# Order of the last attention residual chunk and the first sparse top-k on VectorE

A Trainium2 kernel in raw Bass, reviewed for correctness before it was run.

## The reference

~~~python
import math
import jax, jax.numpy as jnp
from jax import lax
import numpy as np
D_MODEL = 1024
BATCH = 1
SEQ = 512
DEPTH = 2
SB_HEADS = 8
SB_HEAD_DIM = 64
SB_WIDTH = SB_HEADS * SB_HEAD_DIM
DIFF_HEADS = 4
DIFF_QK_DIM = 64
DIFF_V_DIM = 2 * DIFF_QK_DIM
DIFF_QK_WIDTH = DIFF_HEADS * 2 * DIFF_QK_DIM
DIFF_V_WIDTH = DIFF_HEADS * DIFF_V_DIM
ROPE_THETA = 500000.0
ROT_DIM = DIFF_QK_DIM // 4
Q_BLOCK = 128
IN_COLS = 3 * SB_WIDTH + 2 * DIFF_QK_WIDTH + DIFF_V_WIDTH + 2 * D_MODEL
PEER_HEADS = 8
PEER_N_KEYS = 128
PEER_N_EXPERTS = PEER_N_KEYS * PEER_N_KEYS
PEER_TOPK = 16
PEER_QUERY_DIM = 256
PEER_HALF_DIM = PEER_QUERY_DIM // 2
PEER_CHUNK = 128
NORM_EPS = 1e-6
kernel_name = "hybrid_sb_diffattn_peer_adaln"
def rmsnorm(x, g):
    xf = x.astype(jnp.float32)
    y = xf * lax.rsqrt(jnp.mean(xf * xf, axis=-1, keepdims=True) + NORM_EPS)
    return (y * g.astype(jnp.float32)).astype(x.dtype)
def rope_tables(seq_len):
    pos = jnp.arange(seq_len, dtype=jnp.float32)
    inv_freq = 1.0 / (ROPE_THETA ** (jnp.arange(0, ROT_DIM, 2, dtype=jnp.float32) / ROT_DIM))
    ang = pos[:, None] * inv_freq[None, :]
    return jnp.cos(ang), jnp.sin(ang)
def partial_rope(t, cos, sin):
    tf = t.astype(jnp.float32)
    half = ROT_DIM // 2
    t1 = tf[..., :half]
    t2 = tf[..., half:ROT_DIM]
    rot = jnp.concatenate([t1 * cos - t2 * sin, t2 * cos + t1 * sin], axis=-1)
    return jnp.concatenate([rot, tf[..., ROT_DIM:]], axis=-1).astype(t.dtype)
def stick_breaking_attention(q, k, v):
    B, H, S, d = q.shape
    nb = S // Q_BLOCK
    qb = q.reshape(B, H, nb, Q_BLOCK, d).transpose(2, 0, 1, 3, 4)
    kf = k.astype(jnp.float32)
    vf = v.astype(jnp.float32)
    key_pos = jnp.arange(S)
    scale = 1.0 / math.sqrt(d)
    def block(args):
        qi, i = args
        z = jnp.einsum('bhqd,bhkd->bhqk', qi.astype(jnp.float32), kf) * scale
        q_pos = i * Q_BLOCK + jnp.arange(Q_BLOCK)
        mask = key_pos[None, :] < q_pos[:, None]
        log_fail = jnp.where(mask, jax.nn.log_sigmoid(-z), 0.0)
        after = lax.cumsum(log_fail, axis=3, reverse=True) - log_fail
        w = jnp.where(mask, jnp.exp(jax.nn.log_sigmoid(z) + after), 0.0)
        return jnp.einsum('bhqk,bhkd->bhqd', w, vf)
    out = lax.map(block, (qb, jnp.arange(nb)))
    return out.transpose(1, 2, 0, 3, 4).reshape(B, H, S, d).astype(v.dtype)
def diff_attention(q, k, v, lam):
    B, H, _, S, d = q.shape
    dv = v.shape[-1]
    nb = S // Q_BLOCK
    qb = q.reshape(B, H, 2, nb, Q_BLOCK, d).transpose(3, 0, 1, 2, 4, 5)
    kf = k.astype(jnp.float32)
    vf = v.astype(jnp.float32)
    key_pos = jnp.arange(S)
    scale = 1.0 / math.sqrt(d)
    def block(args):
        qi, i = args
        s = jnp.einsum('bhcqd,bhckd->bhcqk', qi.astype(jnp.float32), kf) * scale
        q_pos = i * Q_BLOCK + jnp.arange(Q_BLOCK)
        mask = key_pos[None, :] <= q_pos[:, None]
        p = jax.nn.softmax(jnp.where(mask, s, -jnp.inf), axis=-1)
        w = p[:, :, 0] - lam * p[:, :, 1]
        return jnp.einsum('bhqk,bhkd->bhqd', w, vf)
    out = lax.map(block, (qb, jnp.arange(nb)))
    return out.transpose(1, 2, 0, 3, 4).reshape(B, H, S, dv).astype(v.dtype)
def token_mixer(h, w_in, gate_b, lam_params, subln_g, w_b_sb, w_b_diff, w_out, cos, sin, lam_init):
    B, S, _ = h.shape
    proj = h @ w_in
    sizes = [SB_WIDTH, SB_WIDTH, SB_WIDTH, DIFF_QK_WIDTH, DIFF_QK_WIDTH, DIFF_V_WIDTH, D_MODEL]
    splits = [int(s) for s in np.cumsum(sizes)]
    sb_q, sb_k, sb_v, d_q, d_k, d_v, g_sb_pre, g_diff_pre = jnp.split(proj, splits, axis=-1)
    def heads(t, n, d):
        return t.reshape(B, S, n, d).transpose(0, 2, 1, 3)
    y_sb = stick_breaking_attention(heads(sb_q, SB_HEADS, SB_HEAD_DIM),
                                    heads(sb_k, SB_HEADS, SB_HEAD_DIM),
                                    heads(sb_v, SB_HEADS, SB_HEAD_DIM))
    y_sb = y_sb.transpose(0, 2, 1, 3).reshape(B, S, SB_WIDTH)
    dq = d_q.reshape(B, S, DIFF_HEADS, 2, DIFF_QK_DIM).transpose(0, 2, 3, 1, 4)
    dk = d_k.reshape(B, S, DIFF_HEADS, 2, DIFF_QK_DIM).transpose(0, 2, 3, 1, 4)
    dq = partial_rope(dq, cos, sin)
    dk = partial_rope(dk, cos, sin)
    lp = lam_params.astype(jnp.float32)
    lam = jnp.exp(jnp.sum(lp[0] * lp[1])) - jnp.exp(jnp.sum(lp[2] * lp[3])) + lam_init
    y_diff = diff_attention(dq, dk, heads(d_v, DIFF_HEADS, DIFF_V_DIM), lam)
    y_diff = rmsnorm(y_diff, subln_g) * (1.0 - lam_init)
    y_diff = y_diff.transpose(0, 2, 1, 3).reshape(B, S, DIFF_V_WIDTH)
    g_sb = jax.nn.sigmoid(g_sb_pre + gate_b[:D_MODEL])
    g_diff = jax.nn.sigmoid(g_diff_pre + gate_b[D_MODEL:])
    merged = g_sb * (y_sb @ w_b_sb) + g_diff * (y_diff @ w_b_diff)
    return merged @ w_out
def peer_mixer(h, wq, subkeys, u, v):
    B, S, D = h.shape
    q = (h @ wq).astype(jnp.float32).reshape(B, S, PEER_HEADS, 2, PEER_HALF_DIM)
    scores = jnp.einsum('bshcd,hcnd->bshcn', q, subkeys.astype(jnp.float32))
    s_top, i_top = lax.top_k(scores, PEER_TOPK)
    cand = s_top[..., 0, :, None] + s_top[..., 1, None, :]
    cand_idx = i_top[..., 0, :, None] * PEER_N_KEYS + i_top[..., 1, None, :]
    cand = cand.reshape(B, S, PEER_HEADS, PEER_TOPK * PEER_TOPK)
    cand_idx = cand_idx.reshape(B, S, PEER_HEADS, PEER_TOPK * PEER_TOPK)
    best, pos = lax.top_k(cand, PEER_TOPK)
    expert_idx = jnp.take_along_axis(cand_idx, pos, axis=-1)
    gates = jax.nn.softmax(best, axis=-1)
    T = B * S
    E = PEER_HEADS * PEER_TOPK
    nc = T // PEER_CHUNK
    hc = h.reshape(nc, PEER_CHUNK, D)
    ic = expert_idx.reshape(nc, PEER_CHUNK, E)
    gc = gates.reshape(nc, PEER_CHUNK, E)
    def chunk(args):
        hh, ii, gg = args
        u_sel = jnp.take(u, ii, axis=0)
        a = jnp.einsum('cd,ced->ce', hh.astype(jnp.float32), u_sel.astype(jnp.float32))
        act = jax.nn.gelu(a, approximate=False) * gg
        v_sel = jnp.take(v, ii, axis=0)
        return jnp.einsum('ce,ced->cd', act, v_sel.astype(jnp.float32))
    out = lax.map(chunk, (hc, ic, gc))
    return out.reshape(B, S, D).astype(h.dtype)
def setup_inputs(seed: int = 0) -> dict:
    key = jax.random.key(seed)
    ks = jax.random.split(key, 20)
    f32 = jnp.float32
    D = D_MODEL
    nrm = lambda k, shape, s: jax.random.normal(k, shape, f32) * s
    return {
        "x": nrm(ks[0], (BATCH, SEQ, D), 1.0),
        "c": nrm(ks[1], (BATCH, D), 1.0),
        "norm1_g": 1.0 + nrm(ks[2], (DEPTH, D), 0.02),
        "norm2_g": 1.0 + nrm(ks[3], (DEPTH, D), 0.02),
        "ada_w": nrm(ks[4], (DEPTH, D, 6 * D), 0.5 * D ** -0.5),
        "ada_b": nrm(ks[5], (DEPTH, 6 * D), 0.02),
        "w_in": nrm(ks[6], (DEPTH, D, IN_COLS), D ** -0.5),
        "gate_b": nrm(ks[7], (DEPTH, 2 * D), 0.02),
        "diff_lambda": nrm(ks[8], (DEPTH, 4, DIFF_QK_DIM), 0.1),
        "diff_subln_g": 1.0 + nrm(ks[9], (DEPTH, DIFF_V_DIM), 0.02),
        "w_branch_sb": nrm(ks[10], (DEPTH, SB_WIDTH, D), SB_WIDTH ** -0.5),
        "w_branch_diff": nrm(ks[11], (DEPTH, DIFF_V_WIDTH, D), DIFF_V_WIDTH ** -0.5),
        "w_out": nrm(ks[12], (DEPTH, D, D), D ** -0.5),
        "peer_wq": nrm(ks[13], (DEPTH, D, PEER_HEADS * PEER_QUERY_DIM), D ** -0.5),
        "peer_subkeys": nrm(ks[14], (DEPTH, PEER_HEADS, 2, PEER_N_KEYS, PEER_HALF_DIM), PEER_HALF_DIM ** -0.5),
        "peer_u": nrm(ks[15], (DEPTH, PEER_N_EXPERTS, D), D ** -0.5),
        "peer_v": nrm(ks[16], (DEPTH, PEER_N_EXPERTS, D), 1.0),
        "final_g": 1.0 + nrm(ks[17], (D,), 0.02),
    }
def reference(x, c, norm1_g, norm2_g, ada_w, ada_b, w_in, gate_b, diff_lambda, diff_subln_g,
              w_branch_sb, w_branch_diff, w_out, peer_wq, peer_subkeys, peer_u, peer_v, final_g):
    S = x.shape[1]
    cos, sin = rope_tables(S)
    c_act = jax.nn.silu(c)
    for i in range(DEPTH):
        lam_init = 0.8 - 0.6 * math.exp(-0.3 * i)
        mod = c_act @ ada_w[i] + ada_b[i]
        shift1, scale1, gate1, shift2, scale2, gate2 = jnp.split(mod[:, None, :], 6, axis=-1)
        h = rmsnorm(x, norm1_g[i]) * (1.0 + scale1) + shift1
        y = token_mixer(h, w_in[i], gate_b[i], diff_lambda[i], diff_subln_g[i],
                        w_branch_sb[i], w_branch_diff[i], w_out[i], cos, sin, lam_init)
        x = x + (gate1 * y).astype(x.dtype)
        h = rmsnorm(x, norm2_g[i]) * (1.0 + scale2) + shift2
        y = peer_mixer(h, peer_wq[i], peer_subkeys[i], peer_u[i], peer_v[i])
        x = x + (gate2 * y).astype(x.dtype)
    return rmsnorm(x, final_g)
_drawn_inputs = setup_inputs
def setup_inputs(seed=0):
    import zlib
    import numpy as np
    out = dict(_drawn_inputs(seed))
    spreads = {}
    factors = {'gate_b': 4.031, 'diff_subln_g': 3.279, 'final_g': 2.872}
    for name, (base, spread) in spreads.items():
        noise = np.random.default_rng([zlib.crc32(name.encode()), seed]).standard_normal(out[name].shape)
        drawn = base * np.exp(spread * noise) if base else spread * noise
        out[name] = __import__('jax').numpy.asarray(drawn.astype(out[name].dtype))
    for name, factor in factors.items():
        out[name] = (out[name] * factor).astype(out[name].dtype)
    return out
~~~

## The kernel before

This version passed the check below.

Parts that the change does not touch are left out, as marked.

~~~python
import math
from contextlib import ExitStack
import numpy as np
import concourse.bass as bass
from concourse import mybir
F32 = mybir.dt.float32
U32 = mybir.dt.uint32
ALU = mybir.AluOpType
ACT = mybir.ActivationFunctionType
AX = mybir.AxisListType
P = 128
D = 1024
KD = D // P
SEQ = 512
CH = SEQ // P
DEPTH = 2
HD = 64
TURNS = 4
MT = D // P
N_KEYS = 128
N_EXPERTS = N_KEYS * N_KEYS
HEADS = 8
TOPK = 16
EPS = 1e-6
ROT = 16
ROPE_THETA = 500000.0
SCALE = 1.0 / math.sqrt(HD)
MOD_BLOCKS = 6 * D // 512
FIRST_BLOCKS = 4
TURN_BLOCKS = MOD_BLOCKS // TURNS
GATE1, SHIFT2, GAIN2, GATE2, SHIFT1, GAIN1 = range(6)
RING = 8
GCH = 2
UNITS = HEADS * GCH
ROWS = 2 * TOPK
DT0 = GCH * P
ND = CH - GCH
NT = ND * P
TILES = N_KEYS
HALF = TILES // 2
STREAM = 4
STREAMED = 2 * TILES
BATCH = 8
P_ACT = 3
NB = NT // BATCH
BLOCKS = 4
G_START = 302
G_BANK = [6, 4]
KEPT = 4
ENDS = [0, 8, 16, 24, 32, 40, 44, 48]
G_ROW = 161
G_END = 192
KEEP0 = 16 * 23
KEEP1 = 16 * 27
LOWEST = -3.0e38
LAM_INIT = [0.8 - 0.6 * math.exp(-0.3 * i) for i in range(DEPTH)]
IDENT, NEG_UPPER, NEG_ONES, STRICT, NEG_MASK, ROPE_PERM = range(6)
N_CONST = 6
Y_BANK = [6, 0, 6, 0]
OUT_BANK = [0, 2, 4, 0]
TR_BANK = [[4, 6, 0, 2], [0, 2, 4, 2]]
A_WQKV = 0
A_SOFT = 6144
A_W = 7168
A_QKV = 8192
A_L = 12288
A_P = 16384
A_WT = 18432
A_YN = 19456
A_ROPE = 19712
A_YSB = 20736
A_YD = 22784
A_MERGED = 24832
A_SIG = 28928
A_WOUT = 8192
A_MW = 0
A_ADAW = 24832
A_ACC = 28928
A_BIAS = 30464
A_RING = 0
A_QW = 20736
A_QST = 23040
A_OUT_TMP = 24064
A_ACT = 8192
A_SC0 = 24576
A_STREAM = 24832
A_H2 = 28928
A_Q1 = 30976
A_ONEHOT = 32512
A_TOPK = 33024
A_ADAW2 = 32256
ARENA = 34304
def build(nc, io, out):
    with ExitStack() as ctx:
        def sb(name, shape, dt=F32):
            return ctx.enter_context(nc.sbuf_tensor(name, shape, dt))
        def sem(name):
            return ctx.enter_context(nc.semaphore(name))
        ps = ctx.enter_context(nc.psum_tensor("ps", [P, 8, 512], F32))
# ... lines 100 to 147 left out
        L = part(A_L, 2, CH, SEQ)
# ... lines 149 to 213 left out
        x_dram = nc.dram_tensor("x_scratch", (P, CH, D), F32, kind="Internal").ap()
        gate_dram = nc.dram_tensor("gate_scratch", (P, NB, BATCH * HALF), F32, kind="Internal").ap()
        mod_dram = nc.dram_tensor("mod_scratch", (P, 2, D), F32, kind="Internal").ap()
        S = {n: sem(n) for n in (
# ... lines 218 to 1083 left out
        def _(dve):
# ... lines 1085 to 1262 left out
                split_picks()
                read_picks(pre[:, c, 0:2, head * TOPK:(head + 1) * TOPK])
                dve.tensor_scalar(less_t[:, head // 2 % 2, 2 * c + head % 2, :], best_t, best_t[:, 0:1], None,
                                  ALU.subtract).then_inc(S["td_done"], 1)
            def gates_dense(l, i):
                dve.wait_ge(S["exp_t_done"], BLOCKS * l + i + 1)
                park()
                dve.tensor_reduce(gsum_t, gexp_t, AX.X, ALU.add)
                dve.drain()
                dve.reciprocal(rsum_t, gsum_t)
                dve.drain()
                return dve.tensor_tensor(pre[:, :, 2, 2 * i * TOPK:2 * (i + 1) * TOPK].rearrange("p c (h k) -> p c h k", h=2),
                                         gexp_t.rearrange("p (c h) k -> p c h k", c=ND),
                                         rsum_t.rearrange("p (c h) -> p c h", c=ND).unsqueeze(3)
                                         .broadcast_to([P, ND, 2, TOPK]), ALU.mult)
            def gate_rows(l, j):
                dve.wait_ge(S["gate_exp"], UNITS * l + j + 1)
                dve.reciprocal(rsum, gsum[:, j % 2:j % 2 + 1])
                dve.drain()
                dve.wait_ge(S["gelu_done"], UNITS * l + j + 1)
                dve.scalar_tensor_tensor(coef, gel[:, j % 2, :], rsum, gexp[:, j % 2, :], ALU.mult, ALU.mult)
                dve.drain()
            def rows(l, first, end):
                for n in range(first, end):
                    block, k = n // TOPK, n % TOPK
                    row = ring[:, n % RING, :]
                    of_u = block == 0 or block % 2 == 1 and block < 2 * UNITS - 1
                    j = (block + 1) // 2 if of_u else min(block // 2 - 1, UNITS - 1) + block // (2 * UNITS - 1)
                    if k == 0 and not of_u:
                        gate_rows(l, j)
                        if j + 2 < UNITS:
                            topk(l, j + 2)
                    dve.wait_ge(row_in[n % RING], 1024 * l + 16 * (n // RING) + 16)
                    if of_u:
                        dve.tensor_tensor_reduce(row, row, h2[:, j % 2, :], 1.0, 0.0, ALU.mult, ALU.add,
                                                 dots[:, j % 2, k:k + 1]).then_inc(S["row_used"], 1)
                        if k == TOPK - 1:
                            dve.drain().then_inc(S["dots_done"], 1)
                    else:
                        total = peer_sum[:, j % 2, :]
                        dve.scalar_tensor_tensor(total, row, coef[:, k:k + 1], total,
                                                 ALU.mult, ALU.add).then_inc(S["row_used"], 1)
                        dve.drain()
            def columns(l, b):
                s = b % 2
                dve.wait_ge(S["g_done"], NB * l + b + G_START - 1)
                park()
                dve.tensor_tensor(q1[s].rearrange("p (t i) -> p t i", t=BATCH),
                                  iota[:, :].unsqueeze(1).broadcast_to([P, BATCH, P]),
                                  pqgT[:, 0, BATCH * b:BATCH * (b + 1)].unsqueeze(2).broadcast_to([P, BATCH, P]), ALU.is_equal)
                for t in range(P_ACT, BATCH):
                    n = BATCH * b + t
                    last = dve.tensor_scalar(p1[:, s, t * P:(t + 1) * P], iota[:, :], pqgT[:, 1, n:n + 1], pqgT[:, 2, n:n + 1],
                                             ALU.is_equal, ALU.mult)
                last.then_inc(S["q_done"], 1)
            def gate_batch(l, b):
                bank = G_BANK[b % 2]
                dve.wait_ge(S["g_done"], NB * l + b + G_START + 1)
                park()
                acts = act_t[:, :, BATCH * b:BATCH * (b + 1)]
                gate = ps[:, bank:bank + 2, :].rearrange("p a (t i) -> p (a t) i", t=4)[:, :, 0:HALF]
                dve.tensor_tensor(acts, acts, gate.rearrange("p t i -> p i t"), ALU.mult).then_inc(S["gm_done"], 1)
            def gate_maps(l):
                for b in range(NB):
                    columns(l, b)
                    if b >= 1:
                        gate_batch(l, b - 1)
                    rows(l, G_ROW + b, min(G_ROW + b + 1, G_END))
                gate_batch(l, NB - 1)
            def kept_batch(l, part, r):
                slot = r % KEPT
                dve.wait_ge(kept_in[slot], 32 * (NB // KEPT) * l + 16 * (NB // KEPT) * part + 16 * (r // KEPT) + 16)
                acts = act_t[:, 32 * part:32 * part + 32, BATCH * r:BATCH * (r + 1)]
                gate = kept[slot][:, part, :].rearrange("p (t i) -> p i t", t=BATCH)
                dve.tensor_tensor(acts, acts, gate, ALU.mult).then_inc(S["kept_used"], 1)
            def kept_maps(l, part, row0):
                dve.wait_ge(S["a_ev"], HALF * l + HALF // 2 + HALF // 4 * (part + 1) + 2)
                park()
                for r in range(NB):
                    kept_batch(l, part, r)
                    rows(l, row0 + r, row0 + r + 1)
            def channel_mix(l):
                dve.wait_ge(S["tr_done"], 4 * CH * l + 4 * CH)
                park()
                for hd in range(HEADS - 1):
                    rows(l, 20 * hd, 20 * hd + 10)
                    topk_dense(l, hd, 0)
                    if hd == 0:
                        topk(l, 1)
                    rows(l, 20 * hd + 10, 20 * hd + 20)
                    topk_dense(l, hd, 1)
                    if hd % 2 == 0 and hd > 0:
                        gates_dense(l, hd // 2 - 1)
                topk_dense(l, HEADS - 1, 0)
                topk_dense(l, HEADS - 1, 1)
                rows(l, 20 * (HEADS - 1), 20 * (HEADS - 1) + 8)
                gates_dense(l, BLOCKS - 1).then_inc(S["pre_done"], 1)
                rows(l, 20 * (HEADS - 1) + 8, G_ROW)
                dve.wait_ge(S["pq_ev"], ND * l + ND)
                park()
                gate_maps(l)
                rows(l, G_END, KEEP0)
                kept_maps(l, 0, KEEP0)
                rows(l, KEEP0 + NB, KEEP1)
                kept_maps(l, 1, KEEP1)
                rows(l, KEEP1 + NB, UNITS * ROWS)
            def next_norm(l, ch):
                if l < DEPTH:
                    if ch == 0:
                        norm_gain(l, 0)
                        dve.wait_ge(S["st_used"], TILES * (l - 1) + HALF + 32 + STREAM) if l > 0 else None
                    dve.wait_ge(S["sq_done"], CH * l + ch + 1)
                    inv_root_mean(rstd[:, ch:ch + 1], root0[:, ch:ch + 1], ss[:, ch:ch + 1], D)
                    norm_rows(ch, 0, h1)
                else:
                    if ch == 0:
                        dve.wait_ge(S["g_in"], 32 * DEPTH + 16)
                    dve.wait_ge(S["out_sq"], ch + 1)
                    inv_root_mean(rstd[:, ch:ch + 1], root0[:, ch:ch + 1], ss[:, ch:ch + 1], D)
                    dve.scalar_tensor_tensor(h2[:, ch, :], x[:, ch, :], rstd[:, ch:ch + 1], g_row[:, :],
                                             ALU.mult, ALU.mult).then_inc(S["out_ready"], 1)
            def add_to_x(l):
                dve.wait_ge(S["x_back"], 128 * l + 128)
                for c in range(GCH):
                    dve.tensor_tensor(peer_sum[:, c, :], peer_sum[:, c, :], mod[:, GATE2, :], ALU.mult)
                dve.drain()
                for c in range(GCH):
                    dve.tensor_tensor(x[:, c, :], x[:, c, :], peer_sum[:, c, :], ALU.add).then_inc(S["x_new"], 1)
                for c in range(GCH):
                    next_norm(l + 1, c)
                for c in range(ND):
                    if c == 0:
                        dve.wait_ge(S["v_done"], l + 1)
                    else:
                        dve.wait_ge(S["st_used"], TILES * l + TILES + STREAM)
                    dve.tensor_tensor(h1[:, GCH + c, :], ps[:, 2 * c:2 * c + 2, :].rearrange("p a n -> p (a n)"),
                                      mod[:, GATE2, :], ALU.mult)
                    dve.drain()
                    dve.tensor_tensor(x[:, GCH + c, :], x[:, GCH + c, :], h1[:, GCH + c, :], ALU.add).then_inc(S["x_new"], 1)
                dve.drain()
                for c in range(ND):
                    next_norm(l + 1, GCH + c)
            for n in range(FIRST_BLOCKS):
                if n == 0:
                    dve.wait_ge(S["bias_in"], 16)
                if n == TURN_BLOCKS:
                    dve.wait_ge(S["mod_mm"], 1)
                at, acc = 2 * n, mod_acc[:, n % TURN_BLOCKS, 0:256]
                dve.wait_ge(ada_in[at % 3], 16 * (at // 3) + 16)
                for k in range(KD):
                    last = dve.scalar_tensor_tensor(acc, ada_w[at % 3][:, k, :], c_act[:, k:k + 1],
                                                    bias_first[:, n, 0:256] if k == 0 else acc, ALU.mult, ALU.add)
                    if k < KD - 1:
                        dve.drain()
                last.then_inc(S["acc_done"], 2)
            dve.wait_ge(S["mod_mm"], FIRST_BLOCKS)
            dve.wait_ge(S["iota_ev"], 1)
            for l in range(DEPTH):
                if l == 0:
                    for ch in range(CH):
                        next_norm(0, ch)
                dve.memset(bias0, 0.0).then_inc(S["zeros_done"], 1)
                dve.wait_ge(S["small_in"], 48 * l + 48)
                for c in range(2):
                    dve.tensor_tensor(lam_prod[:, c, :], lam_raw[:, 2 * c, :], lam_raw[:, 2 * c + 1, :], ALU.mult)
                dve.drain()
                dve.tensor_reduce(lam_sum[:, :], lam_prod[:, :, :], AX.X, ALU.add).then_inc(S["lam_summed"], 1)
                dve.tensor_scalar(g_sub[:, :], g_sub[:, :], lam_rest[:, bass.ds(l, 1)], None, ALU.mult)
                dve.wait_ge(S["lam_exped"], l + 1)
                dve.tensor_tensor(neg_lam[:, :], lam_exp[:, 1:2], lam_exp[:, 0:1], ALU.subtract)
                dve.drain()
                dve.tensor_tensor(neg_lam[:, :], neg_lam[:, :], lam_init[:, bass.ds(l, 1)], ALU.subtract)
                with dve.Fori(0, TURNS) as t:
                    mix(l * TURNS + t, t)
                with dve.Fori(0, MT // 2) as m2:
                    for s in range(2):
                        m = l * MT + m2 * 2 + s
                        for b in range(2):
                            dve.wait_ge(S["sig_done"], 2 * m + b + 1)
                            dve.wait_ge(m_mm[s], 4 * (l * (MT // 2) + m2) + b + 7)
                            dve.tensor_tensor(sig[:, s, b, :], sig[:, s, b, :], ps[:, 4 * s + 2 + b, :], ALU.mult)
                        dve.drain()
                        dve.tensor_tensor(merged[:, bass.ds(m2 * 2 + s, 1), :].rearrange("p a n -> p (a n)"),
                                          sig[:, s, 0, :], sig[:, s, 1, :], ALU.add).then_inc(S["merged_done"], 1)
                dve.drain()
                norm_gain(l, 1)
                dve.drain()
                def residual(c):
                    for n in range(2):
                        cols = slice(n * 512, (n + 1) * 512)
                        dve.wait_ge(S["wo_done"], 2 * CH * l + 2 * c + n + 1)
                        dve.tensor_tensor(out_tmp, ps[:, OUT_BANK[c] + n, :], mod[:, GATE1, cols], ALU.mult)
                        dve.drain()
                        dve.tensor_tensor(x[:, c, cols], x[:, c, cols], out_tmp, ALU.add).then_inc(S["x_upd"], 1)
                        dve.drain()
                    dve.wait_ge(S["sq2_done"], CH * l + c + 1)
                    inv_root_mean(rstd[:, c:c + 1], root0[:, c:c + 1], ss[:, c:c + 1], D)
                    norm_rows(c, 1, h2)
                for c in range(CH - 1):
                    residual(c)
                dve.wait_ge(S["sc0_ev"], 2 * l + 2)
                park()
                topk(l, 0)
                residual(CH - 1)
                dve.drain()
                dve.memset(peer_sum, 0.0)
                channel_mix(l)
                add_to_x(l)
                dve.drain().then_inc(S["layer_done"], 1)
def shape_constants():
    i, j = np.arange(P)[:, None], np.arange(P)[None, :]
    const = np.zeros((P, N_CONST, P), np.float32)
    const[:, IDENT] = i == j
    const[:, NEG_UPPER] = -1.0 * (i >= j)
    const[:, NEG_ONES] = -1.0
    const[:, STRICT] = i < j
    const[:, NEG_MASK] = -1e30 * (j > i)
    half = ROT // 2
    in_head = j % HD
    const[:, ROPE_PERM] = (1.0 * ((in_head >= half) & (in_head < ROT) & (i == j - half))
                           - 1.0 * ((in_head < half) & (i == j + half)))
    inv_freq = (1.0 / (np.float32(ROPE_THETA) ** (np.arange(0, ROT, 2, dtype=np.float32) / np.float32(ROT))))
    angle = inv_freq.astype(np.float32)[:, None] * np.arange(SEQ, dtype=np.float32)[None, :]
    cos_t, sin_t = np.ones((P, SEQ), np.float32), np.zeros((P, SEQ), np.float32)
    for p in range(P):
        if p % HD < ROT:
            cos_t[p], sin_t[p] = np.cos(angle[p % half]), np.sin(angle[p % half])
    return {"const": const, "cos": cos_t, "sin": sin_t, "iota16": np.arange(TOPK, dtype=np.float32)}
def lay_out(a):
    L = DEPTH
    w_in = a["w_in"].reshape(L, KD, P, -1)
    groups = w_in[..., :6 * 512].reshape(L, KD, P, 6, TURNS, P)
    gates = w_in[..., 6 * 512:].reshape(L, KD, P, 2, MT, P)
    b_sb = a["w_branch_sb"].reshape(L, 4, P, MT, P)
    b_d = a["w_branch_diff"].reshape(L, 4, P, MT, P)
    w_m = np.concatenate([gates[:, :, :, 0], gates[:, :, :, 1], b_sb, b_d], axis=1)
    wq = a["peer_wq"].reshape(L, KD, P, 2 * HEADS, P).transpose(0, 3, 2, 1, 4)
    sub = a["peer_subkeys"].reshape(L, 2 * HEADS, N_KEYS, P).transpose(0, 1, 3, 2)[:, :, :, None, :]
    ada_w = a["ada_w"].reshape(L, KD, P, 2 * MOD_BLOCKS, 256).transpose(0, 3, 2, 1, 4).reshape(-1, P, KD, 256)
    return {
        "x": a["x"][0],
        "c": a["c"].reshape(KD, P).T,
        "norm_g": np.stack([a["norm1_g"], a["norm2_g"]], axis=1).reshape(2 * L, D),
        "ada_w": np.concatenate([ada_w, ada_w[:2 * FIRST_BLOCKS]]),
        "ada_b": np.concatenate([a["ada_b"].reshape(-1), a["ada_b"][0, :FIRST_BLOCKS * 512]])[None, :],
        "w_qkv": groups.transpose(0, 4, 3, 2, 1, 5).reshape(-1, P, KD, P),
        "w_m": w_m.transpose(0, 3, 2, 1, 4).reshape(-1, P, 24, P),
        "w_out": a["w_out"].reshape(L, KD, P, D).transpose(0, 2, 1, 3),
        "w_q": np.concatenate([wq, sub], axis=3).reshape(-1, P, KD + 1, P),
        "gate_b": a["gate_b"].reshape(L, 2 * MT, P).transpose(0, 2, 1),
        "lam": a["diff_lambda"],
        "g_sub": a["diff_subln_g"],
        "u": a["peer_u"].reshape(L * N_EXPERTS, D),
        "v": a["peer_v"].reshape(L * N_EXPERTS, D),
        "final_g": a["final_g"],
    }
def kernel(**inputs):
    import concourse.bacc as bacc
    from concourse.bass_utils import run_bass_kernel_spmd
    laid = lay_out({n: np.asarray(v) for n, v in inputs.items()})
    laid.update(shape_constants())
    nc = bacc.Bacc("TRN2", target_bir_lowering=False, num_devices=1)
    arrays, io = {}, {}
    for name, a in laid.items():
        a = np.ascontiguousarray(a)
        arrays[f"in_{name}_dram"] = a
        io[name] = nc.dram_tensor(f"in_{name}_dram", a.shape, mybir.dt.from_np(a.dtype), kind="ExternalInput").ap()
    out = nc.dram_tensor("out_dram", (1, SEQ, D), F32, kind="ExternalOutput").ap()
    build(nc, io, out)
    r = run_bass_kernel_spmd(nc, [arrays], core_ids=[0])
    return r.results[0]["out_dram"]
~~~

## The change

The attention residual and second norm are finished for all four token chunks before VectorE starts the first PEER top-k. Chunk 3 of `h2` then reaches TensorE sooner, so its transposes and the following query products can overlap `topk(l, 0)` instead of queueing behind it. The top-k keeps its own wait on `sc0_ev`, and `channel_mix` follows as before. No arithmetic changes.

~~~diff
--- before.py
+++ after.py
@@ -1459,12 +1459,12 @@
                     inv_root_mean(rstd[:, c:c + 1], root0[:, c:c + 1], ss[:, c:c + 1], D)
                     norm_rows(c, 1, h2)
                 for c in range(CH - 1):
                     residual(c)
+                residual(CH - 1)
                 dve.wait_ge(S["sc0_ev"], 2 * l + 2)
                 park()
                 topk(l, 0)
-                residual(CH - 1)
                 dve.drain()
                 dve.memset(peer_sum, 0.0)
                 channel_mix(l)
                 add_to_x(l)
~~~

## The check

The check is the build for the chip, then a run in the instruction-level simulator with its race detector on. The run must end, and the outputs must be finite and agree with the reference within bounds. The ways it can end:

A. it passes
B. a data race: two accesses to the same memory (SBUF, PSUM or DRAM) that nothing orders, a PSUM bank conflict among them
C. a semaphore race: a wait that different increments can meet, or an increment or clear that is not ordered with a wait and can change what the wait sees
D. deadlock or hang: instructions wait on each other for ever, whether the build finds the cycle, the simulator stops, or the run times out
E. NaN or inf turns up in an output or on the way
F. wrong values: finite, but they differ from the reference by more than the check allows
G. a read of memory that was never written or still holds another tile's data, or an access out of bounds
H. the build refuses the kernel: no space, an operand or instruction that the hardware rules do not allow, or a check of the builder such as low-precision accumulation
I. the chip stops the program with an error

## The review, before the run

The change moves one call on one engine. The set of instructions, increments and wait values stays the same. What can break is memory shared between `residual(CH - 1)` and `topk(l, 0)`, or a wait that relied on the old order.

**Arena overlap (the doubtful place).**
- `next_norm` writes `h2[:, ch, :]` for ch up to 3, so `h2` holds four chunks of 1024 words. With `A_H2 = 28928` it spans 28928..33024, ending exactly at `A_TOPK = 33024`.
- Chunk 3 is 32000..33024.
- `A_ONEHOT = 32512`, and the space up to `A_TOPK` is 512 words, which fits 2 x 16 x 16 for reading picks. The one-hot scratch is therefore columns 512..1023 of `h2[:, 3, :]`.

Before the change, `topk(l, 0)` used the scratch while chunk 3 of this layer's `h2` did not yet exist. `residual(3)` then wrote `h2[:, 3, :]` over dead scratch.

Every later top-k sits behind the first line of `channel_mix`, `dve.wait_ge(S["tr_done"], 4 * CH * l + 4 * CH)`. That wait says all transposes of the layer have read `h2`.

After the change, `norm_rows(3, 1, h2)` fills 32000..33024 and releases TensorE to transpose it. VectorE then enters `topk(l, 0)`, whose pick reading should write 32512..33024. The `tr_done` wait still comes only afterwards.

**Does another wait order them?**
- The one visible wait in between is `sc0_ev >= 2 * l + 2`. In the passing version VectorE met that wait before producing chunk 3. It therefore cannot depend on chunk 3's transposes.
- `park()` and drains concern VectorE's own work and cannot show that TensorE has finished reading.
- The Trainium skill's "Trainium Architecture — The Big Picture" says engines run independently and synchronise only through semaphores. The TensorE read and the VectorE write are thus unordered.
- Top-k does several operations before the one-hot write, so the transposes may finish first and the numbers may come out right. A race detector would still object. If the write wins, half the features of tokens 384..511 are corrupted.

**Supporting evidence that sparse top-k uses this region.** `read_picks` takes only a destination, so it looks like a helper shared with `topk`. `gate_maps` consumes rows 161..191 only, while sparse top-k calls fire at k == 0 of non-u blocks, such as rows 160 and 192. That keeps top-k out of the time when `q1`, starting at `A_Q1 = 30976`, is in use.

**Deadlock.** `residual(3)` waits for `wo_done` 8l+8 and `sq2_done` 4l+4. A cycle needs TensorE or ScalarE to wait for top-k unit 0 before producing those, for example an exp of unit 0 placed ahead of the square of chunk 3. Those streams are not shown. `gate_rows(l, 0)` first needs that exp at row 32, so early placement is not required. This is possible but less likely.

**Checked and safe.**
- `sc0` at 24576..24832 survives `residual(3)`, because `out_tmp` ends at 24576 and the stream starts at 24832.
- PSUM: `OUT_BANK[3] = 0` is read under the same `wo_done` wait. The visible code gives no sign that the top-k reads PSUM, since its scores were evacuated to `sc0`.
- Counts: `x_upd` is still raised 8 times per layer, and the order of chunks is unchanged.
- `peer_sum` is still cleared after a drain and before the first row accumulates.
- Shapes, dtypes and numerics are untouched. No never-written memory is newly read.

Least trust: `topk(l, 0)` after `residual(CH - 1)` without `tr_done`, already at l = 0.

A 8%, B 75%, C 1%, D 7%, E 1%, F 5%, G 2%, H 1%, I 0%.

Forecast: B.

## The result

The version failed with a data race.

~~~text
RaceCondition: Single-core race (core 0)
WRITE(arena) without proper synchronization with prior op READ(arena) which is PE instruction #1028, but this WRITE is only synchronized with PE instructions through #1015.
Prior Instruction I-3274 :  PE Matmult wait:S[hT_ev]>=12 out=[dt.float32@ps_set+1536:[[4096, 128], [1, 128]]] in=[dt.float32@const_set:[[768, 128], [1, 128]], dt.float32@arena_set+32512:[[34304, 128], [1, 128]]] start_tensor_calc=True stop_tensor_calc=True is_transpose=True tile_size=(128, 128) tile_position=(0, 0) 
Current Instruction I-21455 : DVE TensorTensor out=[dt.float32@arena_set+32512:[[34304, 128], [1, 512]]] in=[dt.uint32@pos_hl_set:[[32, 128], [1, 32], [0, 16]], dt.float32@iota16_set:[[16, 128], [0, 2], [0, 16], [1, 16]]] op=AluOpType.is_equal 
~~~

## The repair

A later version passed the same check. Against the failing version:

~~~diff
--- before.py
+++ after.py
@@ -1455,23 +1455,24 @@
                         dve.drain()
                         dve.tensor_tensor(x[:, c, cols], x[:, c, cols], out_tmp, ALU.add).then_inc(S["x_upd"], 1)
                         dve.drain()
                     dve.wait_ge(S["sq2_done"], CH * l + c + 1)
                     inv_root_mean(rstd[:, c:c + 1], root0[:, c:c + 1], ss[:, c:c + 1], D)
                     norm_rows(c, 1, h2)
                 for c in range(CH - 1):
                     residual(c)
                 residual(CH - 1)
+                dve.drain()
+                dve.memset(peer_sum, 0.0)
+                dve.wait_ge(S["tr_done"], 4 * CH * l + 4 * CH)
                 dve.wait_ge(S["sc0_ev"], 2 * l + 2)
                 park()
                 topk(l, 0)
-                dve.drain()
-                dve.memset(peer_sum, 0.0)
                 channel_mix(l)
                 add_to_x(l)
                 dve.drain().then_inc(S["layer_done"], 1)
 def shape_constants():
     i, j = np.arange(P)[:, None], np.arange(P)[None, :]
     const = np.zeros((P, N_CONST, P), np.float32)
     const[:, IDENT] = i == j
     const[:, NEG_UPPER] = -1.0 * (i >= j)
     const[:, NEG_ONES] = -1.0
~~~

## Which parts matter

Each of these was run through the same check:

- only the part of the repair at lines 1464 to 1464 (from `dve.wait_ge(S["sc0_ev"], 2 * l + 2)`) of the failing version: passed the check
- only the part of the repair at lines 1467 to 1468 (from `dve.drain()`) of the failing version: failed with a data race, as before

## Why

**The shared bytes.** `A_H2 = 28928` and four chunks of `D = 1024` words put `h2` at 28928..33024 of the arena, so chunk 3 is 32000..33024. `A_ONEHOT = 32512` lies inside that chunk, and the space up to `A_TOPK = 33024` is 512 words. The one-hot scratch is therefore columns 512..1023 of `h2[:, 3, :]`.

The tool names these bytes. The earlier access is a PE transpose (`is_transpose=True`) reading 128 columns at `arena_set+32512`, which is the block of chunk 3 that starts at column 512. The later access is a DVE `is_equal` of `pos_hl_set` against `iota16_set`, writing 512 columns at `arena_set+32512`. That write covers the four blocks 512..1023, and the tool reports the first.

**The order of events.** In the passing version VectorE ran `topk(l, 0)` first and `residual(CH - 1)` second. The scratch was dead when `norm_rows(c, 1, h2)` wrote chunk 3 over it on the same engine, and TensorE read the chunk only after that.

In the failing version `residual(CH - 1)` fills chunk 3 and TensorE may begin transposing it. VectorE goes on to `dve.wait_ge(S["sc0_ev"], 2 * l + 2)`, `park()` and `topk(l, 0)`, which writes the scratch.

The `sc0_ev` wait was met before chunk 3 was written in the passing version, so it cannot prove that chunk 3 has been read. `dve.wait_ge(S["tr_done"], 4 * CH * l + 4 * CH)` does order the two engines, but it is the first line of `channel_mix`, after the top-k. So the tool finds the write ordered only behind PE instruction #1015, while the read is #1028.

**The repair.** The insertion before the `sc0_ev` wait adds a drain, a memset of `peer_sum` and `dve.wait_ge(S["tr_done"], 4 * CH * l + 4 * CH)`. That part alone passed. Taking out the old drain and memset after `topk(l, 0)`, alone, failed with the race as before, so it plays no part in the cure.

Inside the insertion no run separates the three lines. The drain and the memset act on VectorE's own work and on `peer_sum`, and neither learns anything from TensorE. The `tr_done` wait is the only line of the three that does. Adding that single line before `topk(l, 0)` should be the smallest repair (not run).

This is a cure: the same count that `channel_mix` already trusted for later top-k calls now also holds back the first one. Judging by the count of four per chunk, its producer needs chunk 3, which `residual(CH - 1)` writes earlier in VectorE's code, and the passing runs show no deadlock. The copy of the wait in `channel_mix` becomes redundant.

The price is that the first top-k no longer overlaps the chunk 3 transposes. Restoring the old order would also remove the race and passed before. Giving the one-hot tile its own space would keep the overlap, but the evidence does not show that space is free (not run).

**Not settled.** The lines that raise `tr_done` and `hT_ev` are left out, so neither the wait that gave #1015 nor the layer of the reported pair is counted out here. No output values of the failing version are shown.

## On a chip

It could do harm: the Trainium skill's "Trainium Architecture — The Big Picture" says engines run in parallel and are ordered only by semaphores, so a one-hot write that overtakes a transpose puts 0/1 values into up to half the features of tokens 384..511. Whether the write would ever arrive early is not shown, since top-k does other work first; this rests on that page and the code's offsets, and no chip run is shown.

## The review in hindsight

The review was right in letter, place and mechanism. The deciding step was arithmetic on the arena constants: `h2` spans 28928..33024, `A_ONEHOT = 32512`, so the scratch is columns 512..1023 of `h2[:, 3, :]`. The tool's two accesses both start at `arena_set+32512`, and the write is 512 wide as the review computed.

The second deciding step was to ask whether any wait that remained could stand in for `tr_done`. The review noted that the passing version met `sc0_ev` before chunk 3 existed, so that wait could not cover the transposes.

One real looseness: "half the features of tokens 384..511 are corrupted" is an upper bound. The write covers four transposed blocks, and those already read when it lands would be intact. The remark about rows 161..191 and `q1` did not prove the assumed scratch address.

## What to carry to other kernels

When calls on one engine are swapped, compare the address ranges of everything each call reads and writes, scratch included, where buffers are carved from one arena by offsets. If a scratch tile overlaps a buffer that another engine reads, the old program order may have been the only protection, and the new order needs a wait on the reader's completion. Check which wait proves that read: one that could be met before the buffer was written proves nothing about that read, and one placed after the overwriting call comes too late.
